# A change to a kernel

A Trainium2 kernel in raw Bass. Each change is traced through the code before it is run; then its result is given, and at the end why.

## The inputs

From the reference program:

~~~python
D_MODEL = 1024
BATCH = 1
SEQ = 256
DEPTH = 2
CHUNK = 64
N_META = 16
EPS = 1e-6
GLA_HEADS = 4
GLA_DV = D_MODEL // 2 // GLA_HEADS
GLA_DK = GLA_DV // 2
GLA_LOWRANK = 16
GLA_TAU = 16.0
FOX_DH = 64
FOX_HEADS = D_MODEL // 2 // FOX_DH
Q_BLOCK = 128
FORGET_BIAS_INIT = 4.0
D_FF = 128 * (-(-8 * D_MODEL // (3 * 128)))
CONV_W = 3
GLA_WIDTH = GLA_HEADS * GLA_DV
FOX_WIDTH = FOX_HEADS * FOX_DH
MIX_WIDTH = GLA_WIDTH + FOX_WIDTH
IN_SIZES = (GLA_HEADS * GLA_DK, GLA_HEADS * GLA_DK, GLA_WIDTH, GLA_WIDTH, GLA_LOWRANK,
            FOX_WIDTH, FOX_WIDTH, FOX_WIDTH, FOX_HEADS)
N_IN = sum(IN_SIZES)
DEPTH_2 = 1
ATTN_HEADS = 8
ATTN_KV_HEADS = 2
ATTN_HEAD_DIM = 64
Q_PER_KV = ATTN_HEADS // ATTN_KV_HEADS
WINDOW = 128
ATTN_BLOCK = WINDOW
ATTN_WIDTH = ATTN_HEADS * ATTN_HEAD_DIM
KV_WIDTH = ATTN_KV_HEADS * ATTN_HEAD_DIM
HGRN_HEADS = 4
HGRN_KEY_DIM = 128
HGRN_VAL_DIM = 128
HGRN_WIDTH = HGRN_HEADS * HGRN_VAL_DIM
HGRN_KEY_WIDTH = HGRN_HEADS * HGRN_KEY_DIM
def setup_inputs(seed=0):
    out = dict(first_inputs(seed))
    for name, value in second_inputs(seed + 1).items():
        if name != "x":
            out[name + "_2"] = value
    return out
def setup_inputs(seed=0):
    import zlib
    import numpy as np
    out = dict(_drawn_inputs(seed))
    spreads = {}
    factors = {'gla_norm': 2.797,
     'ln1_pre_2': 4.45,
     'ln1_post_2': 8.0,
     'ln2_post_2': 36.013,
     'attn_sinks_2': 21.648,
     'attn_out_norm_2': 5.398,
     'hgrn_lb_2': 8.0,
     'hgrn_out_norm_2': 8.0,
     'b_router_group_2': 3.673,
     'b_router_expert_2': 6.757}
    for name, (base, spread) in spreads.items():
        noise = np.random.default_rng([zlib.crc32(name.encode()), seed]).standard_normal(out[name].shape)
        drawn = base * np.exp(spread * noise) if base else spread * noise
        out[name] = __import__('jax').numpy.asarray(drawn.astype(out[name].dtype))
    for name, factor in factors.items():
        out[name] = (out[name] * factor).astype(out[name].dtype)
    return out
~~~

## The kernel

This version passes the check below. Parts that the changes do not touch are left out, as marked.

~~~python
import itertools
from contextlib import ExitStack
import concourse.bass as bass
from concourse import mybir
F32 = mybir.dt.float32
F32R = mybir.dt.float32r
BF16 = mybir.dt.bfloat16
I32 = mybir.dt.int32
U32 = mybir.dt.uint32
ALU = mybir.AluOpType
ACT = mybir.ActivationFunctionType
AX_X = mybir.AxisListType.X
P = 128
DEPTH = 2
META = 16
T = 272
# ... lines 17 to 21 left out
FT = DFF // P
FOX_H = 8
TOK = [(0, META), (META, P), (META + P, P)]
TAIL = T - 2 * P
PT_AT = (0, T, 2 * T - P)
# ... lines 27 to 29 left out
HG_C = 32
# ... lines 31 to 49 left out
SCORE_AT = [0, META, 2 * META + P]
# ... lines 51 to 55 left out
CW = 256
# ... lines 57 to 71 left out
    at = 0
# ... lines 73 to 125 left out
        self.sem, self.order, self.known = sem, order, known
# ... lines 127 to 129 left out
    def event(self, *key):
        self.order.append(self.flat(key))
        return 1
    def after(self, *key):
        return 1 if self.known is None else self.known[self.flat(key)] + 1
def build(nc, A, out, spread, known):
    orders = {}
    with ExitStack() as ctx:
# ... lines 138 to 177 left out
        ident, ones_1, ones_d = (sb(n, [P, P]) for n in ("ident", "ones_1", "ones_d"))
# ... lines 179 to 184 left out
        after = sb("after", [P, P])
        half = sb("half", [P, 2])
        identb, causal = sb("identb", [P, P], BF16), sb("causal", [P, P], BF16)
        restart = sb("restart", [P, T2])
        onesrow = sb("onesrow", [40, T])
        sel = sb("sel", [72, FOX_H], F32R)
# ... lines 191 to 197 left out
        negc = sb("negc", [72, T], F32R)
        nmx, psm, pri = sb("nmx", [P, 24]), sb("psm", [P, 24]), sb("pri", [P, 24])
# ... lines 200 to 218 left out
        gvt, fvt = sb("gvt", [P, 3, 512], at=m), sb("fvt", [P, 3, 512], at=m)
        ft = sb("ft", [P, 2, T], at=m)
        gqT, grT = sb("gqT", [P, 2, T], at=m), sb("grT", [P, 4, T], at=m)
        fqT, fkT = sb("fqT", [P, 4, T], at=m), sb("fkT", [P, 4, T], at=m)
        PTs, PTm = sb("PTs", [P, 2, PT_AT[2]], at=m), sb("PTm", [TAIL, 2, TAIL], at=m)
# ... lines 224 to 226 left out
        Pq = sb("Pq", [P, 2, 3, T], at=m)
# ... lines 228 to 299 left out
        ps = [ctx.enter_context(nc.psum_tensor(f"ps{i}", [P, 512], F32)) for i in range(8)]
# ... lines 301 to 317 left out
        s_mixed = signal("mixed")
# ... lines 319 to 323 left out
        s_logged = signal("logged")
# ... lines 325 to 335 left out
        s_ada_used = signal("ada_used")
# ... lines 337 to 345 left out
        s_turned = signal("turned")
        s_pv = signal("pv")
        s_fox_o = signal("fox_o")
# ... lines 349 to 364 left out
        s_gla_e = signal("gla_e")
        s_gla_u = signal("gla_u")
        s_state = signal("state")
        s_scores = signal("scores")
        s_pexp = signal("pexp")
# ... lines 370 to 391 left out
        s_bc44 = signal("bc44")
# ... lines 393 to 402 left out
        s_negc = signal("negc")
        s_pt_copied = signal("pt_copied")
# ... lines 405 to 448 left out
        def drained(eng, g):
            kind, l, i = g
            if kind in ("out", "down"):
                eng.wait_ge(s_xt.sem, s_xt.after("o" if kind == "out" else "d", l, 2 * i + 1))
            elif kind == "up":
                eng.wait_ge(s_convolved.sem, s_convolved.after(l, i))
            elif kind == "out2":
                eng.wait_ge(s_mixout.sem, s_mixout.after(2 * i + 1))
            else:
                name = (IN_ORDER if kind == "in" else IN2_ORDER)[i][0]
                if name in ACT_DRAINS or name == "gq":
                    eng.wait_ge(s_drained_act.sem, s_drained_act.after(g))
                if name not in ACT_DRAINS:
                    eng.wait_ge(s_drained_dve.sem, s_drained_dve.after(g))
# ... lines 463 to 480 left out
        def pieces(n):
# ... lines 482 to 504 left out
            if kind == "out2":
                cs = slice(CW * i, CW * (i + 1))
# ... lines 507 to 618 left out
        def stat_average(pe, key, i):
            no = STAT_NO[key]
            _, n, ones, w = STATS[no]
            first = 5 if key in SUMMED else 0
            if key == ("n3",):
                if i == first:
                    pe.wait_ge(s_fox_o.sem, s_fox_o.after(DEPTH - 1, 3))
            elif i == first and no:
                other = no - 2 if key[0] == "g" and key[2] else no - 1
                if key[0] == "g" and key[2] == 0:
                    pe.wait_ge(s_fox_o.sem, s_fox_o.after(key[1], 3))
                else:
                    pe.wait_ge(s_logged.sem, s_logged.after(STATS[other][0]))
            if i == 5 and key in SUMMED:
                pe.wait_ge(s_summed.sem, s_summed.after(key, 5))
                src = part_sum[:, 1 if key == ("n3",) else 0, 0:w]
            else:
                pe.wait_ge(s_squared.sem, s_squared.after(key, i))
                src = sq[:, SQ_NO[(key, i)] % 4, 0:w]
            pe.matmul(sum_bank(key)[:, 0:w], ones[:, :], src,
                                          start=(i == first), stop=(i == n - 1)).then_inc(s_averaged.sem, s_averaged.event(key, i))
        def stat_root(act, key):
            no = STAT_NO[key]
            _, n, _, w = STATS[no]
            act.wait_ge(s_averaged.sem, s_averaged.after(key, n - 1))
            if no >= 2:
                root_read(act, STATS[no - 2][0])
            r = rs[:, no % 2, 0:w]
            act.activation(r, sum_bank(key)[:, 0:w], ACT.Ln, bias=epst[:, 0:1]).then_inc(s_logged.sem, s_logged.event(key))
            act.wait_ge(s_logged.sem, s_logged.after(key))
            act.activation(r, r, ACT.Exp, scale=-0.5).then_inc(s_rooted.sem, s_rooted.event(key))
# ... lines 650 to 653 left out
        def split_hi(act, upto):
            while hi_at[0] <= min(upto, EXPERTS_AT - 1):
# ... lines 656 to 660 left out
                act.activation(whi[SLOT[n]][:, 0:nk, :], raw[n % RAW][:, 0:nk, :], ACT.Copy).then_inc(s_w_hi.sem, s_w_hi.event(CHUNKS[n]))
# ... lines 662 to 670 left out
        def x_hi(act, key, k, src, w):
            act.activation(xhi[:, k, 0:w], src, ACT.Copy).then_inc(s_x_hi.sem, s_x_hi.event(key, k))
        def shifted_hi(act, key, sh):
            for k in range(KT):
                act.wait_ge(s_scaled_n.sem, s_scaled_n.after(key, k))
                act.activation(xhi[:, k, 0:T2], XN[:, k, 0:T2], ACT.Identity, bias=mod[:, sh + k:sh + k + 1]).then_inc(s_x_hi.sem, s_x_hi.event(key, k))
# ... lines 677 to 683 left out
        def gemm(pe, g, xkey, w, tokens=False, c0=0, order=range(8), between=None):
            if PREV[g]:
                drained(pe, PREV[g])
# ... lines 687 to 689 left out
            for j in js:
# ... lines 691 to 699 left out
                if tokens:
                    tiles = [(ps[b + 1][:, 0:CW], 0), (ps[b][:, 0:CW], META), (ps[b][:, CW:2 * CW], META + P)] \
                        if w == T else [(ps[b][:, 0:CW], 0), (ps[b][:, CW:2 * CW], P)]
                    for no_, (dst, t0) in enumerate(tiles):
                        for k in range(8):
                            if fresh and no_ == 0:
                                pe.wait_ge(s_x_lo.sem, s_x_lo.after(xkey, k))
                            a = slice(t0, t0 + P)
# ... lines 708 to 711 left out
                else:
                    for at, k in enumerate(order[:nk]):
                        if fresh:
                            pe.wait_ge(s_x_lo.sem, s_x_lo.after(xkey, k))
                        for mt in range(2):
                            c = slice(mt * P, mt * P + P)
                            mm = product(pe, ps[b + mt][:, c0:w], h[:, k, c], lo[:, k, c], xa[:, k0 + k, c0:w],
                                         xb[:, k0 + k, c0:w], at == 0 and j == js[0], at == nk - 1 and j == js[-1])
                        if between is not None:
                            between(k)
# ... lines 722 to 728 stand in the diff
                if at == (part, i):
                    ada_dot(dve, 24 * l + n)
# ... lines 731 to 752 left out
        def _(sp):
# ... lines 754 to 758 left out
            for t, (a, w) in enumerate(TOK):
                src = A["meta_tokens"] if t == 0 else A["x"][0, a - META:a - META + w, :]
# ... lines 761 to 786 left out
        def _(pool):
# ... lines 788 to 800 left out
            pool.memset(ones_d[:, :], 1.0 / D).then_inc(s_consts.sem, s_consts.event("ident"))
# ... lines 802 to 906 left out
        def _(act):
            def drain(g, dst, src, func=ACT.Copy, last=True, **k):
# ... lines 909 to 913 left out
            for l in range(DEPTH):
# ... lines 915 to 923 left out
                stat_root(act, key)
# ... lines 925 to 932 left out
                def probabilities(s):
                    act.wait_ge(s_nmax.sem, s_nmax.after(l, s, 2))
                    if s >= 2:
# ... lines 936 to 948 stand in the diff
                def mix_hi(k):
                    act.wait_ge(s_mixed.sem, s_mixed.after(l, k))
                    x_hi(act, ("mix", l), k, XN[:, k, :], T)
                for i, (name, h) in enumerate(IN_ORDER):
                    g = ("in", l, i)
# ... lines 954 to 959 stand in the diff
                        for t in range(2):
                            o = act.activation(ft[:, t, :], ps[b + t][:, 0:T], ACT.Copy)
                        o.then_inc(s_drained_act.sem, s_drained_act.event("features", g))
                    elif name == "gr" and h == 0:
                        for t in range(2):
                            drain(g, grT[:, t, :], ps[b + t][:, 0:T], ACT.Copy, last=(t == 1))
# ... lines 966 to 970 left out
                            act.activation(grT[:, t, :], grT[:, t, :], ACT.Silu)
                        act.preload_act_table_set("natural_log_exp_and_others")
# ... lines 973 to 980 stand in the diff
                        act.wait_ge(s_fz.sem, s_fz.after(l))
                        act.activation(fl, fz, ACT.Abs).then_inc(s_fl_steps.sem, s_fl_steps.event("fl1", l))
                        act.wait_ge(s_fl_steps.sem, s_fl_steps.after("fl1", l))
                        act.activation(fl, fl, ACT.Exp, scale=-1.0).then_inc(s_fl_steps.sem, s_fl_steps.event("fl2", l))
                        act.wait_ge(s_fl_steps.sem, s_fl_steps.after("fl2", l))
                        act.activation(fl, fl, ACT.Ln, bias=1.0).then_inc(s_fl_steps.sem, s_fl_steps.event("fl3", l))
                        act.wait_ge(s_lf.sem, s_lf.after("summed", l))
                        act.activation(negc[64:72, :], fc, ACT.Copy).then_inc(s_fl_steps.sem, s_fl_steps.event("hi", l))
                    if i == 1:
                        act.wait_ge(s_z.sem, s_z.after(l))
                        act.activation(full, ps[6][:, :], ACT.Abs)
                        act.activation(mt, ps[7][0:META, 64:320], ACT.Abs).then_inc(s_z_steps.sem, s_z_steps.event("za", l))
                        act.wait_ge(s_z_steps.sem, s_z_steps.after("za", l))
                        act.activation(full, full, ACT.Exp, scale=-1.0)
                        act.activation(mt, mt, ACT.Exp, scale=-1.0).then_inc(s_z_steps.sem, s_z_steps.event("zb", l))
                        act.wait_ge(s_z_steps.sem, s_z_steps.after("zb", l))
                        act.activation(full, full, ACT.Ln, bias=1.0)
                        act.activation(mt, mt, ACT.Ln, bias=1.0).then_inc(s_z_steps.sem, s_z_steps.event("zc", l))
                    if i == 2:
                        act.wait_ge(s_gla_d.sem, s_gla_d.after(l))
# ... lines 1001 to 1008 stand in the diff
                        act.wait_ge(s_turned.sem, s_turned.after("features", g))
                        t, big, small = (gvt, 1, 0) if name == "gv" else (fvt, 0, 2)
# ... lines 1011 to 1024 stand in the diff
                split_hi(act, CHUNK_NO[(("out", l, 0), 0)] + 1)
                for h in range(4):
                    act.wait_ge(s_gla_o.sem, s_gla_o.after(l, h))
                    stat_square(act, ("g", l, h), 0, ps[GLA_BANK[h]][:, 0:T])
                for h in range(4):
                    stat_root(act, ("g", l, h))
# ... lines 1031 to 1039 left out
                stat_root(act, key)
# ... lines 1041 to 1045 left out
                for i in range(FT + 2):
                    if i >= FT:
                        split_hi(act, CHUNK_NO[(("up", l, FT - 1), 0)] + 2 + i - FT)
                    if i < FT:
# ... lines 1050 to 1054 left out
                        for t in range(2):
                            f = i + FT * t
                            o = act.activation(cv[:, i % 2, t, c0:T], ps[pair(g) + t][:, c0:T], ACT.Identity,
                                               bias=col("conv_b", l * 2 * FT + f),
# ... lines 1059 to 1064 left out
                    if i >= 2:
                        act.wait_ge(s_hidden.sem, s_hidden.after(l, i - 2))
                        act.activation(hhi[:, i - 2, c0:T], hf[:, i % 2, c0:T], ACT.Copy).then_inc(s_h_hi.sem, s_h_hi.event(l, i - 2))
# ... lines 1068 to 1082 left out
            act.activation(RS(("n3",)), RS(("n3",)), ACT.Ln, bias=epst[:, 0:1]).then_inc(s_logged.sem, s_logged.event(("n3",)))
            act.wait_ge(s_logged.sem, s_logged.after(("n3",)))
            act.activation(RS(("n3",)), RS(("n3",)), ACT.Exp, scale=-0.5).then_inc(s_rooted.sem, s_rooted.event(("n3",)))
            shifted_hi(act, ("n3",), 0)
            act.wait_ge(s_lb_steps.sem, s_lb_steps.after("lb_sub"))
            act.activation(lbt[:, 1, 0:8], lbt[:, 1, 0:8], ACT.Exp).then_inc(s_lb_exp.sem, s_lb_exp.event())
            fl2 = lambda t: t[:, :, :].rearrange("p h t -> p (h t)")
            def probabilities2(s):
# ... lines 1091 to 1093 left out
                for q in range(2):
# ... lines 1095 to 1098 left out
                    act.activation(pri[:, c:c + 1], bc44[:, 36 + h:37 + h], ACT.Exp, bias=nmx[:, c:c + 1]).then_inc(s_pexp2.sem, s_pexp2.event(s, q))
            def turned_copy2(s):
# ... lines 1101 to 1103 left out
                act.activation(PT2[:, s % 2, :], ps[4][:, 0:384], ACT.Copy).then_inc(s_pt2.sem, s_pt2.event(s))
# ... lines 1105 to 1111 left out
            def hgrn_root(p):
                act.wait_ge(s_averaged.sem, s_averaged.after(("h", p), 0))
                act.activation(two(bb, p), ps[2 + p][:, :], ACT.Ln, bias=epst[:, 0:1]).then_inc(s_logged.sem, s_logged.event(("h", p)))
                act.wait_ge(s_logged.sem, s_logged.after(("h", p)))
                act.activation(two(bb, p), two(bb, p), ACT.Exp, scale=-0.5).then_inc(s_rooted.sem, s_rooted.event(("h", p)))
# ... lines 1117 to 1195 left out
            for h in range(2):
                for t in range(2):
                    act.wait_ge(s_htk.sem, s_htk.after(h, t))
                    act.activation(htk_hi[:, t, 512 * h:512 * h + 512], ps[2 * t + h][:, :], ACT.Copy).then_inc(s_htk_hi.sem, s_htk_hi.event(h, t))
            for k in range(0, KT, 2):
                act.wait_ge(s_sorted.sem, s_sorted.after(k))
                act.activation(Xs[:, k, 0:SLOTS], ps[SORT_BANK[k]][:, :], ACT.Copy).then_inc(s_xs_even.sem, s_xs_even.event(k))
                if k == 4:
                    for t in range(2):
                        act.wait_ge(s_r_sub.sem, s_r_sub.after(t))
                        act.activation(rt[:, t, 96:104], rt[:, t, 96:104], ACT.Exp).then_inc(s_r_exp.sem, s_r_exp.event(t))
            def take_a(p):
# ... lines 1208 to 1216 left out
                act.activation(xsl[:, p % 2, 0, :, :], Xs[:, :, bass.ds(at, CAP)], ACT.Copy).then_inc(s_slot_a.sem, s_slot_a.event(p))
            def take_over_a(q):
# ... lines 1219 to 1224 left out
                act.activation(xso[:, 0, :, :], Xs[:, :, bass.ds(at, CAP)], ACT.Copy).then_inc(s_slot_a.sem, s_slot_a.event("over", q))
            def y_left(ab):
# ... lines 1227 to 1233 left out
                act.activation(Yb[:, y % 2, 0:512], ps[4 + 2 * (y % 2)][:, :], ACT.Copy).then_inc(s_y_left.sem, s_y_left.event(y))
            take_a(0)
            take_a(1)
            for p in range(NPAIR + 1):
                f, q, kind = phase_at(p)
                if p >= 1:
# ... lines 1240 to 1242 left out
                    act.activation(hut[:, (p - 1) % 2, :, :].rearrange("p j n -> p (j n)"), ps[2][:, 0:256], ACT.Copy).then_inc(s_hut_copied.sem, s_hut_copied.event(p - 1))
                if kind == "dn":
# ... lines 1245 to 1247 left out
                    act.activation(hut_o[:, :, :].rearrange("p j n -> p (j n)"), ps[3][:, 0:256], ACT.Copy).then_inc(s_hut_copied.sem, s_hut_copied.event("over", q))
                if p == NPAIR:
                    act.wait_ge(s_gain.sem, s_gain.after(0))
                    act.activation(gain[:, 0:512], ps[0][:, :], ACT.Copy).then_inc(s_tail_act.sem, s_tail_act.event("gain"))
# ... lines 1252 to 1254 left out
                if p == NPAIR - 1:
                    for t in range(2):
                        act.wait_ge(s_resid.sem, s_resid.after(t, 0))
                        act.activation(Xtok[:, t, 0:512], ps[RESID_BANK[t][0]][:, :], ACT.Copy).then_inc(s_tail_act.sem, s_tail_act.event("resid", t))
# ... lines 1259 to 1274 left out
            for t in range(2):
                act.wait_ge(s_yl[t], 32)
                act.wait_ge(s_tail_dve.sem, s_tail_dve.after("gates"))
                act.activation(yl[:, t, 0, :], yl[:, t, 0, :], ACT.Copy, scale=rt[:, t, 107:108]).then_inc(s_tail_act.sem, s_tail_act.event("tail_a", t))
            for t in range(2):
# ... lines 1280 to 1282 left out
                act.activation(junk[:, :], yl[:, t, 1, :], ACT.Square, accum_out=ss[:, t:t + 1]).then_inc(s_tail_act.sem, s_tail_act.event("tail_sq", t))
                act.wait_ge(s_tail_act.sem, s_tail_act.after("tail_sq", t))
                act.activation(ss[:, t:t + 1], ss[:, t:t + 1], ACT.Ln, bias=epst[:, 0:1], scale=1.0 / D).then_inc(s_tail_act.sem, s_tail_act.event("tail_ln", t))
                act.wait_ge(s_tail_act.sem, s_tail_act.after("tail_ln", t))
                act.activation(ss[:, t:t + 1], ss[:, t:t + 1], ACT.Exp, scale=-0.5).then_inc(s_tail_act.sem, s_tail_act.event("tail_rt", t))
        @block.vector
        def _(dve):
# ... lines 1290 to 1295 left out
            for l in range(DEPTH):
# ... lines 1297 to 1303 left out
                for k in range(KT + 2):
                    if k < KT:
                        dve.scalar_tensor_tensor(XN[:, k, :], XT[:, k, :], col("attn_norm", 8 * l + k), RS(key), ALU.mult, ALU.mult).then_inc(s_normed.sem, s_normed.event(key, k))
                    if k >= 2:
# ... lines 1308 to 1317 stand in the diff
                        c = s * 3 + q
                        dve.wait_ge(s_pexp.sem, s_pexp.after(l, s, q))
                        dve.reciprocal(pri[0:qn, c:c + 1], psm[0:qn, c:c + 1]).then_inc(s_recip.sem, s_recip.event(l, s, q))
                    for q, (q0, qn) in enumerate(TOK):
                        c = s * 3 + q
                        dve.wait_ge(s_recip.sem, s_recip.after(l, s, q))
# ... lines 1324 to 1330 stand in the diff
                    dve.wait_ge(s_rooted.sem, s_rooted.after(k_))
                    dve.wait_ge(s_fox_o.sem, s_fox_o.after(l, j))
                    dve.scalar_tensor_tensor(XN[:, 4 + j, :], XN[:, 4 + j, :], col("fox_norm", 4 * l + j), RS(k_), ALU.mult, ALU.mult).then_inc(s_mixed.sem, s_mixed.event(l, 4 + j))
# ... lines 1334 to 1346 left out
                for i, (name, h) in enumerate(IN_ORDER):
                    g = ("in", l, i)
                    s = i - 2
                    b = pair(g)
# ... lines 1351 to 1358 stand in the diff
                        dve.wait_ge(s_turned.sem, s_turned.after("features", ("in", l, 5)))
                        for t in range(2):
# ... lines 1361 to 1364 left out
                    elif name == "fk":
                        for t in range(2):
                            o = dve.tensor_copy(fkT[:, 2 * h + t, :], ps[b + t][:, 0:T])
                        o.then_inc(s_drained_dve.sem, s_drained_dve.event(g))
                    if i == 0:
                        for s_ in range(2):
                            dve.memset(Pq[0:META, s_, 0, META:P], 0.0)
                            dve.memset(Pq[:, s_, 1, META + P:2 * P], 0.0)
                        if l == 0:
                            dve.wait_ge(s_consts.sem, s_consts.after("first"))
                            for r0 in (0, 64):
                                dve.tensor_copy(sel[r0:r0 + 8, :], ident[r0:r0 + 8, r0:r0 + 8])
# ... lines 1377 to 1385 left out
                        dve.tensor_tensor(negc[0:8, :], fc, negc[64:72, :].bitcast(F32), ALU.subtract).then_inc(s_negc.sem, s_negc.event(l))
                    if i == 1:
                        split_lo(dve, CHUNK_NO[(g, 0)] + 2)
                        dve.wait_ge(s_z_steps.sem, s_z_steps.after("zc", l))
                        full, mt = la[:, 1:3, :].rearrange("p t n -> p (t n)"), la[0:META, 0, :]
                        dve.scalar_tensor_tensor(full, ps[6][:, :], 0.0, full, ALU.min, ALU.subtract)
                        dve.scalar_tensor_tensor(mt, ps[7][0:META, 64:320], 0.0, mt, ALU.min, ALU.subtract).then_inc(s_la.sem, s_la.event(l))
# ... lines 1393 to 1402 stand in the diff
                        dve.wait_ge(s_gla_e.sem, s_gla_e.after(l))
# ... lines 1404 to 1411 stand in the diff
                            state(c)
                mix_lo(4)
                fox_norm(3)
# ... lines 1415 to 1497 left out
            for k in range(KT):
                dve.scalar_tensor_tensor(XT[:, k, META:T], XT[:, k, META:T], col("final_norm", k), RS(("nf",)), ALU.mult, ALU.mult).then_inc(s_xt.sem, s_xt.event(("f",), k))
            dve.wait_ge(s_xt.sem, s_xt.after(("f",), KT - 1))
            def modulated(key, n_, sh):
                dve.wait_ge(s_gsc.sem, s_gsc.after())
                dve.wait_ge(s_rooted.sem, s_rooted.after(key))
                for i in range(KT + 2):
                    if i < KT:
                        dve.scalar_tensor_tensor(XN[:, i, 0:T2], XT[:, i, META:T], gsc[:, n_, i:i + 1], RS(key), ALU.mult, ALU.mult).then_inc(s_scaled_n.sem, s_scaled_n.event(key, i))
# ... lines 1507 to 1761 left out
            for h in range(2):
                for t in range(2):
                    dve.wait_ge(s_htk_hi.sem, s_htk_hi.after(h, t))
                    cs = slice(512 * h, 512 * h + 512)
# ... lines 1766 to 1878 left out
            for t in range(2):
                dve.wait_ge(s_tail_dve.sem, s_tail_dve.after("tail_y", t))
                for h in range(2):
                    dve.wait_ge(s_resid.sem, s_resid.after("last", t, h))
                    cs = slice(512 * h, 512 * h + 512)
                    dve.tensor_tensor(yl[:, t, 1, cs], ps[LAST_BANK[t][h]][:, :], yl[:, t, 1, cs], ALU.add).then_inc(s_tail_dve.sem, s_tail_dve.event("tail_z", t, h))
            for t in range(2):
                dve.wait_ge(s_tail_dve.sem, s_tail_dve.after("tail_z", t, 1))
                for h in range(2):
                    cs = slice(512 * h, 512 * h + 512)
                    dve.tensor_tensor(yl[:, t, 0, cs], yl[:, t, 1, cs], gain[:, cs], ALU.mult).then_inc(s_tail_dve.sem, s_tail_dve.event("tail_g", t, h))
            for t in range(2):
                dve.wait_ge(s_tail_act.sem, s_tail_act.after("resid", t))
                dve.wait_ge(s_tail_act.sem, s_tail_act.after("tail_rt", t))
                for h in range(2):
                    dve.wait_ge(s_tail_dve.sem, s_tail_dve.after("tail_g", t, h))
                    cs = slice(512 * h, 512 * h + 512)
                    dve.scalar_tensor_tensor(yl[:, t, 1, cs], yl[:, t, 0, cs], ss[:, t:t + 1], Xtok[:, t, cs], ALU.mult, ALU.add).then_inc(s_tail_dve.sem, s_tail_dve.event("done", t, h))
        @block.tensor
        def _(pe):
            pe.wait_ge(s_consts.sem, s_consts.after("ident"))
            pe.wait_ge(s_x, 48)
            for k in range(KT):
                if k >= 4:
                    pe.wait_ge(s_xt.sem, s_xt.after(("x0",), k - 4))
                for t, (a, w) in enumerate(TOK):
                    o = pe.transpose(ps[1 + k % 4][:, a:a + w], xs[0:w, t, k * P:k * P + P], ident[0:w, 0:w])
                o.then_inc(s_x_turned.sem, s_x_turned.event(k))
                if k:
                    stat_average(pe, ("n1", 0), k - 1)
            stat_average(pe, ("n1", 0), KT - 1)
            pe.wait_ge(s_prm, PRM_ALL)
            for b in range(RBLK):
                k = min(P, NROWS - b * P)
                o = pe.transpose(ps[0][:, b * P:b * P + k], prm[0:k, b, :], ident[0:k, 0:k])
            o.then_inc(s_prm_turned.sem, s_prm_turned.event())
# ... lines 1915 to 1971 stand in the diff
                    bank, at, part = GLA_U[c]
                    for p in range(2):
                        for hh in range(2):
# ... lines 1975 to 1979 left out
                def gla_out(h, c):
                    p, hb = h // 2, 64 * (h % 2)
                    t, r0_, rn = GLA_CHUNKS[c]
                    pe.wait_ge(s_state.sem, s_state.after(l, c, p))
                    q0 = TOK[t][0] + r0_
                    o = pe.matmul(ps[GLA_BANK[h]][:, q0:q0 + rn], ST[hb:hb + 64, p, c, :], gqT[hb:hb + 64, p, q0:q0 + rn],
# ... lines 1986 to 1988 left out
                def turn_features(g):
# ... lines 1990 to 1994 left out
                    big, small = (0, 2 * P) if name == "fv" else (META, 0)
                    for t in range(2):
                        for u in range(2):
                            c = big + P * u
                            pe.transpose(ps[b][:, CW * u + P * t:CW * u + P * t + P], ft[:, t, c:c + P], ident[:, :])
                        o = pe.transpose(ps[b + 1][0:META, P * t:P * t + P], ft[:, t, small:small + META], ident[:, :])
                    o.then_inc(s_turned.sem, s_turned.event("features", g))
# ... lines 2002 to 2041 stand in the diff
                    if i == 0:
                        if l == 0:
                            pe.wait_ge(s_small, SMALL_ALL)
# ... lines 2045 to 2050 left out
                    if i == 1:
                        pe.wait_ge(s_glr.sem, s_glr.after(l))
                        pe.wait_ge(s_fz.sem, s_fz.after(l))
                        A_, B_, M_ = slice(META, META + P), slice(META + P, T), slice(0, META)
                        pe.matmul(ps[6][:, 0:256], glr1[:, A_], wa1[:, l, :], start=True, stop=True)
                        pe.matmul(ps[6][:, 256:512], glr1[:, B_], wa1[:, l, :], start=True, stop=True)
                        pe.matmul(ps[7][0:META, 64:320], glr1[:, M_], wa1[:, l, :], start=True, stop=True).then_inc(s_z.sem, s_z.event(l))
                    if i == 2:
# ... lines 2059 to 2061 left out
                        pe.matmul(ps[7][0:META, 64:320], after[0:META, 0:META], la[0:META, 0, :], start=True, stop=True)
# ... lines 2063 to 2067 left out
                drained(pe, ("in", l, 10))
# ... lines 2069 to 2072 left out
                def gla_average(k):
# ... lines 2074 to 2080 left out
                    if k == 5:
                        stat_average(pe, ("g", l, 0), 0)
# ... lines 2083 to 2106 left out
            def scores2(s):
                h = HEADS[s]
                j, g_ = h % 4, h // 4
                hb = 64 * g_
                if s:
                    pe.wait_ge(s_pt2.sem, s_pt2.after(s - 1))
                if s in (0, 4):
                    drained(pe, ("in2", 0, 1 + s))
# ... lines 2115 to 2153 left out
            def hgrn_out(h):
                b = ps[HG_BANK[h // 2]][:, T2 * (h % 2):T2 * (h % 2) + T2]
                for t in range(2):
# ... lines 2157 to 2159 left out
                    for c in range(4 * t, 4 * t + 4):
                        if c == 0:
                            continue
                        q0 = c * HG_C
# ... lines 2164 to 2277 left out
            def halves_wide(kind, bank, x, weights, ab, between=None):
                cs = slice(0, 256) if kind == "ga" else slice(256, 512)
# ... lines 2280 to 2438 left out
~~~

## The check

Each version is built for the chip and then run in the instruction-level simulator with its race detector on. The run must end, and the outputs must be finite and agree with the reference within bounds. A version can fail by a data race, a semaphore race, a deadlock, NaN or inf, wrong values, a read of memory that it has not written, or a refusal by the build. The simulator fills memory that was never written with NaN and refuses most reads of bytes that still belong to an earlier tile.

## Change 1, to the kernel above

~~~diff
--- before.py
+++ after.py
@@ -722,7 +722,7 @@
                 mm.then_inc(s_w_used.sem, s_w_used.event(CHUNKS[n]))
         def product_done(eng, g):
             eng.wait_ge(s_w_used.sem, s_w_used.after(g, 2 if g[0] == "down" else 0))
-        ADA_AT = [("in", i) for i in (1, 2, 3, 3, 4, 5, 5, 6, 9, 9, 10, 10)] + [("out", i) for i in range(4)] + \
+        ADA_AT = [("in", i) for i in (1, 3, 3, 3, 5, 5, 5, 7, 9, 9, 10, 10)] + [("out", i) for i in range(4)] + \
                  [("up", i) for i in range(0, 16, 2)]
         def ada_pieces(dve, l, part, i):
             for n, at in enumerate(ADA_AT):
@@ -936,13 +936,13 @@
                         act.wait_ge(s_turned.sem, s_turned.after(l, s - 2))
                     for q, (q0, qn) in enumerate(TOK):
                         c = s * 3 + q
-                        act.activation(Pq[0:qn, s % 2, q, 0:q0 + qn], ps[4][0:qn, SCORE_AT[q]:SCORE_AT[q] + q0 + qn], ACT.Exp, bias=nmx[0:qn, c:c + 1], accum_out=psm[0:qn, c:c + 1]).then_inc(s_pexp.sem, s_pexp.event(l, s, q))
+                        act.activation(Pq[0:qn, s % 2, q, 0:q0 + qn], ps[4 + s % 2][0:qn, SCORE_AT[q]:SCORE_AT[q] + q0 + qn], ACT.Exp, bias=nmx[0:qn, c:c + 1], accum_out=psm[0:qn, c:c + 1]).then_inc(s_pexp.sem, s_pexp.event(l, s, q))
                 def turned_copy(h):
                     act.wait_ge(s_turned.sem, s_turned.after(l, h))
                     if h >= 2:
-                        act.wait_ge(s_pv.sem, s_pv.after(l, h - 2))
-                    act.activation(PTm[:, h % 2, :], ps[5][0:TAIL, PT_AT[2]:PT_AT[2] + TAIL], ACT.Copy)
-                    act.activation(PTs[:, h % 2, :], ps[5][:, 0:PT_AT[2]], ACT.Copy).then_inc(s_pt_copied.sem, s_pt_copied.event(l, h))
+                        act.wait_ge(s_pv.sem, s_pv.after(l, h // 2 - 1))
+                    act.activation(PTm[:, h % 2, :], ps[4 + h % 2][0:TAIL, PT_AT[2]:PT_AT[2] + TAIL], ACT.Copy)
+                    act.activation(PTs[:, h % 2, :], ps[4 + h % 2][:, 0:PT_AT[2]], ACT.Copy).then_inc(s_pt_copied.sem, s_pt_copied.event(l, h))
                 def fox_square(j):
                     act.wait_ge(s_fox_o.sem, s_fox_o.after(l, j))
                     stat_square(act, ("f", l, j), 0, XN[:, 4 + j, :])
@@ -954,6 +954,14 @@
                     s = i - 2
                     b = pair(g)
                     full, mt = la[:, 1:3, :].rearrange("p t n -> p (t n)"), la[0:META, 0, :]
+                    if i in (4, 6, 8):
+                        probabilities(i - 2)
+                        probabilities(i - 1)
+                    if i in (5, 7, 9, 11):
+                        stat_root(act, ("f", l, (i - 5) // 2))
+                    if i in (3, 5, 7, 9):
+                        turned_copy(i - 3)
+                        turned_copy(i - 2)
                     if name in ACT_DRAINS:
                         product_done(act, g)
                     if name in ("gv", "fv"):
@@ -973,8 +981,6 @@
                     elif name == "fq":
                         for t in range(2):
                             drain(g, fqT[:, 2 * h + t, :], ps[b + t][:, 0:T], ACT.Copy, last=(t == 1), scale=0.125)
-                    if i in (5, 7, 9):
-                        stat_root(act, ("f", l, (i - 5) // 2))
                     if i < 2:
                         split_hi(act, CHUNK_NO[(g, 0)] + 2)
                     if i == 0:
@@ -1001,8 +1007,9 @@
                         act.activation(kd[:, 1:3, :].rearrange("p t n -> p (t n)"), ps[6][:, :], ACT.Exp, scale=1 / 16.0)
                         act.activation(kd[0:META, 0, :], ps[7][0:META, 64:320], ACT.Exp, scale=1 / 16.0)
                         act.activation(dec[:, :], ps[7][:, 340:348], ACT.Exp, scale=1 / 16.0).then_inc(s_gla_e.sem, s_gla_e.event(l))
-                    if 0 <= s < FOX_H:
-                        probabilities(s)
+                    if i == 2:
+                        probabilities(0)
+                        probabilities(1)
                     if i < 11:
                         split_hi(act, CHUNK_NO[(g, 0)] + 2)
                     if name in ("gv", "fv"):
@@ -1011,14 +1018,11 @@
                         cs = slice(CW * h, CW * h + CW)
                         drain(g, t[:, big:big + 2, cs], ps[b][:, :].rearrange("p (t n) -> p t n", t=2), last=False)
                         drain(g, t[0:META, small, cs], ps[b + 1][0:META, 0:CW])
-                    if i in (4, 6, 8, 10):
-                        fox_square((i - 4) // 2)
-                    if 0 <= s < FOX_H:
-                        turned_copy(s)
+                    if i in (3, 5, 7, 9):
+                        fox_square((i - 3) // 2)
                 product_done(act, ("in", l, 11))
                 mix_hi(4)
                 drain(("in", l, 11), gqT[:, 1, :], ps[pair(("in", l, 11)) + 1][:, 0:T], ACT.Copy, scale=0.125)
-                stat_root(act, ("f", l, 3))
                 mix_hi(5)
                 mix_hi(6)
                 mix_hi(7)
@@ -1308,10 +1312,10 @@
                         x_lo(dve, key, k - 2, XN[:, k - 2, :], T)
                 split_lo(dve, CHUNK_NO[(("in", l, 0), 0)] + 1)
                 def maxima(s):
-                    dve.wait_ge(s_scores.sem, s_scores.after(l, s))
+                    dve.wait_ge(s_scores.sem, s_scores.after(l, s // 2))
                     for q, (q0, qn) in enumerate(TOK):
                         c = s * 3 + q
-                        dve.tensor_reduce(nmx[0:qn, c:c + 1], ps[4][0:qn, SCORE_AT[q]:SCORE_AT[q] + q0 + qn], AX_X,
+                        dve.tensor_reduce(nmx[0:qn, c:c + 1], ps[4 + s % 2][0:qn, SCORE_AT[q]:SCORE_AT[q] + q0 + qn], AX_X,
                                           ALU.max, negate=True).then_inc(s_nmax.sem, s_nmax.event(l, s, q))
                 def normalise(s):
                     for q, (q0, qn) in enumerate(TOK):
@@ -1324,7 +1328,7 @@
                         v = Pq[0:qn, s % 2, q, 0:q0 + qn]
                         dve.tensor_scalar(v, v, pri[0:qn, c:c + 1], None, ALU.mult).then_inc(s_prob.sem, s_prob.event(l, s, q))
                 def fox_out(j):
-                    dve.wait_ge(s_pv.sem, s_pv.after(l, 2 * j + 1))
+                    dve.wait_ge(s_pv.sem, s_pv.after(l, j))
                     dve.tensor_copy(XN[:, 4 + j, :], ps[6][:, 0:T]).then_inc(s_fox_o.sem, s_fox_o.event(l, j))
                 def fox_norm(j):
                     k_ = ("f", l, j)
@@ -1351,8 +1355,14 @@
                     if i == 10:
                         for c in range(2):
                             state(c)
-                    if 0 <= s < FOX_H:
-                        maxima(s)
+                    if i in (2, 4, 6, 8):
+                        maxima(i - 2)
+                        maxima(i - 1)
+                    if i in (4, 6, 8):
+                        normalise(i - 2)
+                        normalise(i - 1)
+                    if i in (5, 7, 9):
+                        fox_norm((i - 5) // 2)
                     if name not in ACT_DRAINS:
                         product_done(dve, g)
                     if name == "gk":
@@ -1393,10 +1403,11 @@
                         if l == 0:
                             dve.wait_ge(s_bc.sem, s_bc.after())
                             dve.tensor_copy(bc44[:, :], ps[5][:, 0:44]).then_inc(s_bc44.sem, s_bc44.event())
-                    if 0 <= s < FOX_H:
-                        normalise(s)
-                    if i in (4, 6, 8, 10):
-                        fox_out((i - 4) // 2)
+                    if i == 2:
+                        normalise(0)
+                        normalise(1)
+                    if i in (3, 5, 7, 9):
+                        fox_out((i - 3) // 2)
                     if i < 11:
                         split_lo(dve, CHUNK_NO[(g, 0)] + 2)
                     if name == "gk":
@@ -1404,8 +1415,6 @@
                         dve.wait_ge(s_turned.sem, s_turned.after("features", g))
                         dve.tensor_tensor(kd[:, 1:3, :], kd[:, 1:3, :], ps[b][:, :].rearrange("p (t n) -> p t n", t=2), ALU.mult)
                         dve.tensor_tensor(kd[0:META, 0, :], kd[0:META, 0, :], ps[b + 1][0:META, 0:CW], ALU.mult).then_inc(s_drained_dve.sem, s_drained_dve.event(g))
-                    if i in (5, 7, 9):
-                        fox_norm((i - 5) // 2)
                     ada_pieces(dve, l, "in", i)
                     if i == 10:
                         for c in range(2, 5):
@@ -1915,57 +1924,58 @@
             pe.wait_ge(s_consts.sem, s_consts.after("first"))
             for l in range(DEPTH):
                 key = ("n1", l)
-                def scores(s, qs):
-                    h, p, hb = s, s // 2, 64 * (s % 2)
-                    if s == 0:
-                        pe.wait_ge(s_negc.sem, s_negc.after(l))
-                    else:
-                        pe.wait_ge(s_pexp.sem, s_pexp.after(l, s - 1, 2))
-                    if s % 4 == 0:
-                        drained(pe, ("in", l, 3 * (s // 4)))
-                        drained(pe, ("in", l, 3 * (s // 4) + 1))
+                def scores(m, qs):
+                    if qs[0] == 0:
+                        if m == 0:
+                            pe.wait_ge(s_negc.sem, s_negc.after(l))
+                            if l == 0:
+                                pe.wait_ge(s_bc44.sem, s_bc44.after())
+                        else:
+                            pe.wait_ge(s_pt_copied.sem, s_pt_copied.after(l, 2 * m - 1))
+                        if m % 2 == 0:
+                            drained(pe, ("in", l, 3 * (m // 2)))
+                            drained(pe, ("in", l, 3 * (m // 2) + 1))
                     for q in qs:
                         q0, qn = TOK[q]
                         end, a = q0 + qn, SCORE_AT[q]
-                        pe.matmul(ps[4][0:qn, a:a + end], fqT[hb:hb + 64, p, q0:end], fkT[hb:hb + 64, p, 0:end], start=True, stop=False)
-                        pe.matmul(ps[4][0:qn, a:a + end], sel[:, h:h + 1].broadcast_to([72, qn]), negc[:, 0:end], start=False, stop=False)
-                        o = pe.matmul(ps[4][0:qn, a + q0:a + end], identb[0:qn, 0:qn], causal[0:qn, 0:qn], start=False, stop=True)
+                        for u in range(2):
+                            pe.matmul(ps[4 + u][0:qn, a:a + end], sel[:, 2 * m + u:2 * m + u + 1].broadcast_to([72, qn]), negc[:, 0:end], start=True, stop=False)
+                        for u in range(2):
+                            hb = slice(64 * u, 64 * u + 64)
+                            pe.matmul(ps[4 + u][0:qn, a:a + end], fqT[hb, m, q0:end], fkT[hb, m, 0:end], start=False, stop=False)
+                        for u in range(2):
+                            o = pe.matmul(ps[4 + u][0:qn, a + q0:a + end], identb[0:qn, 0:qn], causal[0:qn, 0:qn], start=False, stop=True)
                     if qs[-1] == 2:
-                        o.then_inc(s_scores.sem, s_scores.event(l, s))
+                        o.then_inc(s_scores.sem, s_scores.event(l, m))
                 def turn_head(h):
-                    if h == 0:
-                        pe.wait_ge(s_gla_e.sem, s_gla_e.after(l))
-                        if l == 0:
-                            pe.wait_ge(s_bc44.sem, s_bc44.after())
-                    else:
-                        pe.wait_ge(s_pt_copied.sem, s_pt_copied.after(l, h - 1))
                     pe.wait_ge(s_prob.sem, s_prob.after(l, h, 2))
-                    pr = Pq[:, h % 2, :, :]
+                    pr, b = Pq[:, h % 2, :, :], ps[4 + h % 2]
                     at = PT_AT[1] + META - P
-                    pe.transpose(ps[5][:, at:at + P], pr[:, 1, P:2 * P], ident[:, :])
+                    pe.transpose(b[:, at:at + P], pr[:, 1, P:2 * P], ident[:, :])
                     at = PT_AT[2] + TAIL - P
-                    pe.transpose(ps[5][0:TAIL, at:at + P], pr[:, 2, 2 * P:T], ident[:, :])
+                    pe.transpose(b[0:TAIL, at:at + P], pr[:, 2, 2 * P:T], ident[:, :])
                     at = PT_AT[1] + META
-                    pe.transpose(ps[5][:, at:at + P], pr[:, 2, P:2 * P], ident[:, :])
-                def turn_meta(h):
-                    pr = Pq[:, h % 2, :, :]
-                    pe.transpose(ps[5][:, 0:META], pr[0:META, 0, 0:P], ident[0:META, 0:META])
-                    pe.transpose(ps[5][:, META:META + P], pr[:, 1, 0:P], ident[:, :])
-                    pe.transpose(ps[5][:, META + P:T], pr[:, 2, 0:P], ident[:, :]).then_inc(s_turned.sem, s_turned.event(l, h))
-                def values(h):
-                    j, hb = h // 2, 64 * (h % 2)
-                    if h % 2 == 0 and j:
-                        pe.wait_ge(s_fox_o.sem, s_fox_o.after(l, j - 1))
-                    if h % 4 == 0:
-                        drained(pe, ("in", l, 2 + 3 * (h // 4)))
-                    pe.wait_ge(s_pt_copied.sem, s_pt_copied.after(l, h))
-                    pe.matmul(ps[6][hb:hb + 64, 0:T], fvt[:, 0, 64 * h:64 * h + 64], PTs[:, h % 2, 0:T], start=True, stop=False)
-                def values_rest(h):
-                    hb = 64 * (h % 2)
-                    d = ps[6][hb:hb + 64, :]
-                    cs = slice(64 * h, 64 * h + 64)
-                    pe.matmul(d[:, P:T], fvt[:, 1, cs], PTs[:, h % 2, PT_AT[1]:PT_AT[2]], start=False, stop=False)
-                    pe.matmul(d[:, 2 * P:T], fvt[0:TAIL, 2, cs], PTm[:, h % 2, :], start=False, stop=True).then_inc(s_pv.sem, s_pv.event(l, h))
+                    pe.transpose(b[:, at:at + P], pr[:, 2, P:2 * P], ident[:, :])
+                    pe.transpose(b[:, 0:META], pr[0:META, 0, 0:P], ident[0:META, 0:META])
+                    pe.transpose(b[:, META:META + P], pr[:, 1, 0:P], ident[:, :])
+                    pe.transpose(b[:, META + P:T], pr[:, 2, 0:P], ident[:, :]).then_inc(s_turned.sem, s_turned.event(l, h))
+                def values(m):
+                    if m:
+                        pe.wait_ge(s_fox_o.sem, s_fox_o.after(l, m - 1))
+                    if m % 2 == 0:
+                        drained(pe, ("in", l, 2 + 3 * (m // 2)))
+                    for u in range(2):
+                        pe.wait_ge(s_pt_copied.sem, s_pt_copied.after(l, 2 * m + u))
+                    for u in range(2):
+                        cs = slice(128 * m + 64 * u, 128 * m + 64 * u + 64)
+                        pe.matmul(ps[6][64 * u:64 * u + 64, 0:T], fvt[:, 0, cs], PTs[:, u, 0:T], start=True, stop=False)
+                    for u in range(2):
+                        cs = slice(128 * m + 64 * u, 128 * m + 64 * u + 64)
+                        pe.matmul(ps[6][64 * u:64 * u + 64, P:T], fvt[:, 1, cs], PTs[:, u, PT_AT[1]:PT_AT[2]], start=False, stop=False)
+                    for u in range(2):
+                        cs = slice(128 * m + 64 * u, 128 * m + 64 * u + 64)
+                        o = pe.matmul(ps[6][64 * u:64 * u + 64, 2 * P:T], fvt[0:TAIL, 2, cs], PTm[:, u, :], start=False, stop=True)
+                    o.then_inc(s_pv.sem, s_pv.event(l, m))
                 def gla_increment(c):
                     t, r0_, rn = GLA_CHUNKS[c]
                     rows = slice(r0_, r0_ + rn)
@@ -2002,40 +2012,32 @@
                 def within(k):
                     if k == 2 and i and IN_ORDER[i - 1][0] in ("gk", "gv", "fv"):
                         turn_features(("in", l, i - 1))
-                    if k == 0 and i in (6, 8, 10):
-                        stat_average(pe, ("f", l, (i - 6) // 2), 0)
+                    if k == 0 and i in (5, 7, 9, 11):
+                        stat_average(pe, ("f", l, (i - 5) // 2), 0)
                     if i == 9 and k < 4:
                         if k == 0:
                             pe.wait_ge(s_logged.sem, s_logged.after(("f", l, 1)))
                         mod_columns(pe, 3 * l, (2 * k, 2 * k + 1))
-                    if 4 <= i < 4 + FOX_H and k == 0:
-                        values(i - 4)
-                    if 4 <= i < 4 + FOX_H and k == 1:
-                        values_rest(i - 4)
-                    if 3 <= i < 3 + FOX_H and k == 3:
-                        turn_head(i - 3)
-                    if 3 <= i < 3 + FOX_H and k == 4:
-                        turn_meta(i - 3)
-                    if 2 <= i < 2 + FOX_H and k == 5:
-                        scores(i - 2, (0, 1))
-                    if 2 <= i < 2 + FOX_H and k == 6:
-                        scores(i - 2, (2,))
-                    if i == 10 and k == 5:
+                    if i in (2, 4, 6, 8) and k == 2:
+                        scores(i // 2 - 1, (0, 1))
+                    if i in (2, 4, 6, 8) and k == 3:
+                        scores(i // 2 - 1, (2,))
+                    if i in (3, 5, 7, 9) and k in (3, 4):
+                        turn_head(i - 3 + k - 3)
+                    if i in (3, 5, 7, 9) and k == 7:
+                        values((i - 3) // 2)
+                    if i == 10 and k == 2:
                         drained(pe, ("in", l, 6))
                         drained(pe, ("in", l, 8))
-                        pe.wait_ge(s_pexp.sem, s_pexp.after(l, FOX_H - 1, 2))
                         gla_increment(0)
                         gla_increment(1)
-                    if i == 11 and k == 2:
-                        pe.wait_ge(s_pt_copied.sem, s_pt_copied.after(l, FOX_H - 1))
+                    if i == 10 and k == 3:
                         gla_increment(2)
                         gla_increment(4)
-                    if i == 11 and k == 3:
+                    if i == 10 and k == 7:
                         for p in range(2):
                             pe.wait_ge(s_state.sem, s_state.after(l, 1, p))
                         gla_increment(3)
-                    if i == 11 and k == 6:
-                        stat_average(pe, ("f", l, 3), 0)
                 for i, (name, h) in enumerate(IN_ORDER):
                     gemm(pe, ("in", l, i), key, T, between=within)
                     s = i - 2
~~~

### Trace

1. Hunks in order.
 - `ADA_AT`: moves dots n=1..7 to i=3,3,3,5,5,5,7.
 - ACT `probabilities`/`turned_copy`: bank `ps[4 + s % 2]`, pv indexed by pair.
 - ACT loop: head pairs at the start of i=4,6,8 (i=2 mid-body), copies at 3,5,7,9, `stat_root` of f at 5,7,9,11, `fox_square` at 3,5,7,9.
 - DVE: `maxima`, `normalise`, `fox_out`, `fox_norm` moved alike.
 - PE: `scores`, `values` per pair, `turn_meta` and `values_rest` folded in, `s_gla_e` and `s_pexp` waits removed.
 - `within`: new slots, f averages at 5,7,9,11, GLA increments at i=10.

2. Do the scores fit and accumulate correctly? `SCORE_AT`=[0,16,160]. Ranges are 0..16, 16..160 and 160..432, inside 512 columns. For each q and u the sel product opens with start=True, then the q·k product and the causal product add. The two heads interleave, but in banks 4 and 5. A later q's start clears bits only after the earlier q's group in that bank has ended, and the data stays. Row tiles 0-63 and 64-127 write different banks, so the row-tile rule in the Trainium skill's PSUM page is met. Heads 2m and 2m+1 use sel columns 2m+u and fqT block m, the same mapping as before.

3. Who frees banks 4 and 5? For m=1 at i=4, `s_pt_copied.after(l, 1)` follows both copies, and those follow turning, normalising and the exponentials. For m=0, l=0, `s_bc44` frees ps[5]. DVE makes that copy at i=1 after `s_la`, which needs only PE's i=1 work, so PE can wait at i=2, k=2. For l=1 the waits are negc and the drains of gemms 0 and 1. The left-out lines hold the earlier users of ps[5].

4. First pair, by engine. PE i=2 k=2,3 issues scores(0). DVE i=2 runs maxima(0),(1). ACT i=2 waits `s_gla_d` (PE, end of i=2), exponentiates, then runs probabilities(0),(1). DVE normalises. PE i=3 turns the features of gemm 2 at k=2, then heads 0 and 1 at k=3,4. ACT ends i=2 with the fvt drain and copies both heads at the start of i=3. PE k=7 runs values(0) after `drained(in,2)` and both copies. DVE fox_out(0) waits pv 0 and ACT fox_square(0) waits fox_o 0. No cycle appears.

5. Middle pair, i=6. `turn_features(in,5)` stands before scores(2) in `within`, so ACT's wait on those features inside i=5 clears before it reaches probabilities(4). DVE normalise(4),(5) precedes its ft copy, which waits features 5, turned at PE i=6 k=2. `drained` of gemms 3 and 4 is ready. It runs through.

6. Last pair, i=8 and 9. scores(3) waits pt_copied 5 (ACT i=7). values(3) at i=9 k=7 waits copies 6 and 7. `turned_copy(6)` waits `s_pv.after(l, 2)`, from i=7. PTs has two slots by head parity, and pair m-1's pv covers both.

7. Removed `s_gla_e` wait: ps[6] is read by ACT's kd exponential at i=2 and overwritten by values(0). ACT issues that read before the first pt_copied, ACT is strict FIFO, and values(0) waits those copies, so the read is behind. Removed `s_pexp` wait before `gla_increment(0)`: values(3), earlier on PE, waited pt_copied 7, after the last ACT read of banks 4 and 5. Increment 3 at i=10 k=7 needs state(1). DVE runs that at the start of i=10 from increments issued at k=2, so no loop arises there.

8. Ada dots: `mod_columns(pe, 3*l, ...)` at i=9 presumably takes dots 0..7, the last now at i=7, still ahead. The queue that loads the ada slabs is in left-out lines.

9. Statistics: f0 is squared at ACT i=3, averaged at PE i=5 k=0 and rooted at ACT i=5. f1 is averaged and rooted at 7, f2 at 9, f3 at 11. Each average waits the previous `s_logged`. Root f2 waits the reader of f0's root, fox_norm(0) at DVE i=5. No cycle.

10. What shares the statistics bank? In `stat_average`, g head 0 waits fox_o 3, so it takes ps[6], while head 1 waits the stat two back, f3, so f sums lie in the other bank. At i=9 of the old order, banks 0-3 held gemms, 4 scores, 5 turned heads and 6 pv, which leaves ps[7] for both the f sums and `mod_columns`. The guard agrees: `pe.wait_ge(s_logged.sem, s_logged.after(("f", l, 1)))` before `mod_columns` protects ACT's read of an f sum. The body of `mod_columns` and `sum_bank` are left out, so this is inference.

11. Is that guard still the right one? Before, average f1 ran at PE i=8 and f2 at i=10, so at i=9 the latest ACT read of the bank was f1's Ln, which the wait covers. Now `if k == 0 and i in (5, 7, 9, 11)` issues average f2 at i=9 k=0, just ahead of `if i == 9 and k < 4`. ACT's `stat_root(("f", l, 2))` sits at the start of its i=9: it waits averaged(f,2), then reads `sum_bank(key)[:, 0:w]` with Ln. PE waits logged(f,1), already required by average f2 itself, then writes mod columns at k=0..3. Nothing orders the f2 Ln after or before those writes. Disjoint columns do not help: the Trainium skill's PSUM page says a TensorE write and a ScalarE read of one bank and quadrant collide even at disjoint columns. Overlap is likely too, since both are released by the same average.

12. Remaining places: mix_hi(7) waits mixed 7 from fox_norm(3), which has root f3 from ACT i=11. That closes. PT copies in ps[4] end at column 432, within the bank.

13. The pair rewrite itself holds. The weak place is the mod-column guard, left at f1 while f2's average moved ahead of it. The forecast is an unordered PE write against ACT's read in ps[7], a bank conflict; the doubt lies in the left-out bank assignment.

Verdict before the run: it fails with a data race (chance of passing: 32 in 100).

### Result

The version failed with a data race.

~~~text
PsumBankConflict: PSUM bank conflict (core 0): Activation READ(ps7) and the earlier PE WRITE(ps7) both use PSUM bank 7, partitions 0-31, and nothing orders them: the earlier instruction is PE instruction #678 and engine Activation is only synchronized with PE instructions through #668.
Prior Instruction I-6695 :  PE Matmult out=[dt.float32@ps7_set+7:[[512, 128], [1, 1]]] in=[dt.float32@ones_1_72_set:[[128, 128], [1, 1]], dt.float32@adr_107_set+896:[[1024, 128], [1, 128]]] start_tensor_calc=True stop_tensor_calc=True tile_size=(128, 128) tile_position=(0, 0)  update:S[s_ada_used]++1
Current Instruction I-1358 : ACT Activation wait:S[s_mixed]>=1 out=[dt.float32@rs_70_set+272:[[544, 128], [1, 272]]] in=[dt.float32@ps7_set+64:[[512, 128], [1, 272]], dt.float32@epst_101_set:[[1, 128], [1, 1]], 1, 0] func=ActivationFunctionType.Ln  update:S[s_logged]++1
~~~

## Trying a fix

Step 11 found it. In the message, ps7 column 7 is the PE `mod_columns` write of PE instruction #678, and the read from column 64 is ACT's f2 `Ln`. The guard needs f2, but after k=2, since ACT likely first drains gemm 8's features turned there.

~~~diff
--- before.py
+++ after.py
@@ -2015,8 +2015,8 @@
                     if k == 0 and i in (5, 7, 9, 11):
                         stat_average(pe, ("f", l, (i - 5) // 2), 0)
-                    if i == 9 and k < 4:
-                        if k == 0:
-                            pe.wait_ge(s_logged.sem, s_logged.after(("f", l, 1)))
-                        mod_columns(pe, 3 * l, (2 * k, 2 * k + 1))
+                    if i == 9 and k >= 4:
+                        if k == 4:
+                            pe.wait_ge(s_logged.sem, s_logged.after(("f", l, 2)))
+                        mod_columns(pe, 3 * l, (2 * k - 8, 2 * k - 7))
                     if i in (2, 4, 6, 8) and k == 2:
                         scores(i // 2 - 1, (0, 1))
~~~

The column writes now follow the f2 `Ln`. At k=4 the features of gemm 8 have been turned, so ACT can reach that root, and no cycle shows. All eight columns still come within i=9, before dot 8 likely reuses the slab. The risk is the left-out reader of the columns, which may be unordered against average f3, now at i=11 k=0 instead of k=6, or another hidden bank conflict. Chance of passing: 73 in 100.

The patched version passed the check.

The pass confirms that no access to ps7 is left unordered in the check; the patched version was not run on a chip. It cures the fault: the Ln read, and only then eight column writes. It gives up the columns' slots at k=0..3, and PE must now wait for the f2 `Ln` at k=4. That gemm 8's features hold ACT until k=2 rests on the left-out `IN_ORDER`; no run tested an earlier guard. The slot of the f2 average is printed too: placed behind the columns at i=9, that average would also put the `Ln` behind them.

## Why change 1 failed

Two engines' accesses to one PSUM bank and quadrant need an order, whatever their columns. Before the change averages ran at i=6, 8, 10, so f2's came after the mod columns on PE, and the Ln's wait on its average put that read behind them.

The Trainium skill's PSUM page gives `PSUM_COLLISION` and wrong read data for such a pair. A chip would be harmed when they overlap (not run).

The trace in hindsight. Step 11 decided it, but it is too wide in one place. The message has ACT synchronized with PE through #668, ten instructions before the write of column 7. If #668 is the turn of gemm 8's features at k=2, as the try supposes, the columns written at k=0 and k=1 were already ordered before the `Ln`, and those at k=2 and k=3 were not. The average alone then did not release the `Ln`, as step 11 has it. The new average slots 5, 7, 9, 11 stand, as do the score end at column 432 and step 9's reader of f0's root.

One detail of step 1 is loose and does not bear on the fault: of dots n=1..7 only n=1, 4 and 7 change place, since n=2, 3 stay at i=3 and n=5, 6 at i=5. Steps 2, 4 and 9 hold.

Step 10 inferred the shared bank from the guard, since `sum_bank` and the body of `mod_columns` are left out; the message settles it as ps7. Step 8's dots 0..7 agree with column 7. Step 3's earlier users of ps[5] rested on left-out lines; the patched version leaves that order as it is, and it passed. The runs showed no second fault.

To carry over. When a PE matmul that another engine reads is moved ahead of other PE writes to the same PSUM bank and quadrant, check that its reader is ordered against those writes, for example by a guard before them that names the newest reader, even where the columns are disjoint.
